# A change to a kernel

A Trainium2 kernel in raw Bass. Each change is traced through the code before it is run; then its result is given, and at the end why.

## The inputs

From the reference program:

~~~python
D_MODEL = 1024
BATCH = 1
SEQ = 256
DEPTH = 1
CHUNK = 64
Q_BLOCK = 128
DSA_HEADS = 8
DSA_HEAD_DIM = D_MODEL // DSA_HEADS
IDX_HEADS = 8
IDX_DIM = 64
IDX_TOPK_MAX = 256
GLA_HEADS = 4
GLA_DK = D_MODEL // 2 // GLA_HEADS
GLA_DV = D_MODEL // GLA_HEADS
GATE_RANK = 16
GATE_TAU = 16.0
N_EXPERTS = 32
TOP_K = 4
D_FF = D_MODEL
SWIGLU_LIMIT = 7.0
SWIGLU_ALPHA = 1.702
EXPERT_BLOCK = 128
EPS = 1e-6
IN_SIZES = (DSA_HEADS * DSA_HEAD_DIM, DSA_HEADS * DSA_HEAD_DIM, DSA_HEADS * DSA_HEAD_DIM,
            IDX_HEADS * IDX_DIM, IDX_DIM, IDX_HEADS,
            GLA_HEADS * GLA_DK, GLA_HEADS * GLA_DK, GLA_HEADS * GLA_DV, GLA_HEADS * GLA_DV,
            GATE_RANK, D_MODEL, D_MODEL)
IN_WIDTH = sum(IN_SIZES)
kernel_name = 'hybrid_dsa_gla_moe_adaln_block'
_drawn_inputs = setup_inputs
def setup_inputs(seed: int = 0) -> dict:
    key = jax.random.key(seed)
    ks = jax.random.split(key, 24)
    D = D_MODEL
    def nrm(k, shape, scale):
        return jax.random.normal(k, shape, jnp.float32) * scale
    return {
        'x': nrm(ks[0], (BATCH, SEQ, D), 1.0),
        'c': nrm(ks[1], (BATCH, D), 1.0),
        'w_ada': nrm(ks[2], (DEPTH, D, 6 * D), D ** -0.5),
        'b_ada': nrm(ks[3], (DEPTH, 6 * D), 0.02),
        'norm1_g': 1.0 + nrm(ks[4], (DEPTH, D), 0.02),
        'w_in': nrm(ks[5], (DEPTH, D, IN_WIDTH), D ** -0.5),
        'w_gate_lr': nrm(ks[6], (DEPTH, GATE_RANK, GLA_HEADS * GLA_DK), GATE_RANK ** -0.5),
        'b_gate': nrm(ks[7], (DEPTH, GLA_HEADS * GLA_DK), 0.1),
        'gla_norm_g': 1.0 + nrm(ks[8], (DEPTH, GLA_DV), 0.02),
        'w_branch_a': nrm(ks[9], (DEPTH, DSA_HEADS * DSA_HEAD_DIM, D), (DSA_HEADS * DSA_HEAD_DIM) ** -0.5),
        'w_branch_b': nrm(ks[10], (DEPTH, GLA_HEADS * GLA_DV, D), (GLA_HEADS * GLA_DV) ** -0.5),
        'w_out': nrm(ks[11], (DEPTH, D, D), D ** -0.5),
        'norm2_g': 1.0 + nrm(ks[12], (DEPTH, D), 0.02),
        'router_w': nrm(ks[13], (DEPTH, D, N_EXPERTS), D ** -0.5),
        'router_b': nrm(ks[14], (DEPTH, N_EXPERTS), 0.01),
        'w_gate_up': nrm(ks[15], (DEPTH, N_EXPERTS, D, 2 * D_FF), D ** -0.5),
        'b_gate_up': nrm(ks[16], (DEPTH, N_EXPERTS, 2 * D_FF), 0.02),
        'w_down': nrm(ks[17], (DEPTH, N_EXPERTS, D_FF, D), D_FF ** -0.5),
        'b_down': nrm(ks[18], (DEPTH, N_EXPERTS, D), 0.02),
        'final_g': 1.0 + nrm(ks[19], (D,), 0.02),
    }
def setup_inputs(seed=0):
    import zlib
    import numpy as np
    out = dict(_drawn_inputs(seed))
    spreads = {}
    factors = {'gla_norm_g': 3.889,
     'b_gate_up': 6.732,
     'b_down': 8.0,
     'final_g': 7.897,
     'router_b': 3.764}
    for name, (base, spread) in spreads.items():
        noise = np.random.default_rng([zlib.crc32(name.encode()), seed]).standard_normal(out[name].shape)
        drawn = base * np.exp(spread * noise) if base else spread * noise
        out[name] = __import__('jax').numpy.asarray(drawn.astype(out[name].dtype))
    for name, factor in factors.items():
        out[name] = (out[name] * factor).astype(out[name].dtype)
    return out
~~~

## The kernel

This version passes the check below. Parts that the changes do not touch are left out, as marked.

~~~python
import itertools
import math
from contextlib import ExitStack
import concourse.bass as bass
from concourse import mybir
F32 = mybir.dt.float32
I32 = mybir.dt.int32
BF16 = mybir.dt.bfloat16
ALU = mybir.AluOpType
ACT = mybir.ActivationFunctionType
AX = mybir.AxisListType
ds = bass.ds
P = 128
CHUNK = 64
EPS = 1e-6
IDX_DIM = 64
GATE_TAU = 16.0
TOP_K = 4
# ... lines 19 to 24 left out
SLOTS = 64
# ... lines 26 to 59 left out
def hybrid_block(nc, x, c, w_ada, b_ada, norm1_g, w_in, w_gate_lr, b_gate, gla_norm_g, w_branch_a, w_branch_b, w_out,
                 norm2_g, router_w, router_b, w_gate_up, b_gate_up, w_down, b_down, final_g, out):
    _, T, D = x.shape
    TT, KT = T // P, D // P
# ... lines 64 to 69 left out
    E = w_gate_up.shape[1]
    MAXB = E + T * TOP_K // SLOTS
# ... lines 72 to 84 left out
    with ExitStack() as ctx:
        KB = 1024
        base = 16512
        def sb(name, at_kb, shape, dt=F32):
            return nc.alloc_sbuf_tensor_at(name, shape, dt, offset=base + int(at_kb * KB))
        def sem(name):
            return ctx.enter_context(nc.semaphore(name))
# ... lines 92 to 112 left out
        h2 = sb("h2", 112, [P, TT, D])
# ... lines 114 to 136 left out
        sh2 = sb("sh2", 176, [P, D])
# ... lines 138 to 146 left out
        ones = sb("ones", 194.5, [P, P])
        before = sb("before", 195, [P, P])
# ... lines 149 to 181 left out
        rs = small("rs", [P, 8])
# ... lines 183 to 188 left out
        chosen = sb("chosen", 189, [P, TT, 3, E])
# ... lines 190 to 195 left out
        first_slot = small("first_slot", [P, TT])
        steps8 = small("steps8", [P, T // SLOTS])
        over = sb("over", 188.25, [P, E, T // SLOTS])
        rpart = sb("rpart", 98, [P, T])
        u0 = sb("u0", 128, [P, D])
# ... lines 201 to 204 left out
        table = small("table", [1, 2 * (MAXB + 1) + 2 * E + 1], I32)
        ends = [0, MAXB + 1, 2 * (MAXB + 1), 2 * (MAXB + 1) + E, 2 * (MAXB + 1) + 2 * E, 2 * (MAXB + 1) + 2 * E + 1]
        table_e, table_w, table_x, table_used, table_n = (table[0:1, a:b] for a, b in zip(ends, ends[1:]))
        sorts_row = small("sorts_row", [P, E])
        sorts_col = small("sorts_col", [3 * E, 1])
        place_of = small("place_of", [3 * E, E])
        key_row = sb("key_row", 187, [P, E])
        ranks = sb("ranks", 188, [P, TT, E])
# ... lines 213 to 222 stand in the diff
        expert_no = small("expert_no", [3 * E, 1])
        of_block = small("of_block", [3 * E, MAXB + 1])
        primer = small("primer", [P, 14])
        iota = small("iota", [P, SLOTS])
        warm = small("warm", [P, 2])
        param_rows = sb("param_rows", 144, [4 * KT + GH, P])
# ... lines 229 to 234 stand in the diff
        zrow = sb("zrow", 148.25, [1, 512], BF16)
        xg = sb("xg", 128, [P, 4, P])
        gx = sb("gx", 130, [P, 512])
        gcl = sb("gcl", 132, [P, 512])
# ... lines 239 to 242 left out
        sel = sb("sel", 144, [P, TT, SLOTS])
        chosen2 = sb("chosen2", 144.5, [P, TT, 2, SLOTS], BF16)
# ... lines 245 to 254 left out
        esel = sb("esel", 148, [3 * E, SLOTS], BF16)
        final = sb("final", 0, [P, TT, D])
        junk2 = sb("junk2", 132, [P, D])
        landing = [sb(f"landing{i}", at, [P, 2, 2048]) for i, at in enumerate((152, 168, 104))]
        fgl = sb("fgl", 152, [P, D])
        bank = [ctx.enter_context(nc.psum_tensor(f"bank{i}", [P, 512], F32)) for i in range(8)]
        sum_bank = [[bank[6], bank[7]], [bank[0], bank[1]]]
        gu_bank = [bank[4], bank[3]]
        x_bank, a_bank = bank[2], bank[5]
        tile_full = sem("tile_full")
        out_act = sem("out_act")
        out_dve = sem("out_dve")
        piece_in = [sem(f"piece_in{i}") for i in range(NP2)]
        x_in, wsm_in, wgl_in, late_in = (sem(n) for n in ("x_in", "wsm_in", "wgl_in", "late_in"))
        param_in, param_full, param_out = (sem(n) for n in ("param_in", "param_full", "param_out"))
        g2_in, fg_in, brow_in = sem("g2_in"), sem("fg_in"), sem("brow_in")
        modq_ready = sem("modq_ready")
        pool_step, dve_step, act_step = sem("pool_step"), sem("dve_step"), sem("act_step")
        consts_ready = sem("consts_ready")
        gain1_ready = sem("gain1_ready")
        csig_ready, silc_ready, xss_ready, xvar_ready, xroot_ready, xn_ready = (
            sem(n) for n in ("csig_ready", "silc_ready", "xss_ready", "xvar_ready", "xroot_ready", "xn_ready"))
        softp_ready, gsum_ready, gexp_ready, gdiff_ready, gdec_ready, kd_ready = (
            sem(n) for n in ("softp_ready", "gsum_ready", "gexp_ready", "gdiff_ready", "gdec_ready", "kd_ready"))
        rel_used, at_masked, s_ready = sem("rel_used"), sem("at_masked"), sem("s_ready")
        nmx_ready, exp_ready, prob_ready, gsig_ready = sem("nmx_ready"), sem("exp_ready"), sem("prob_ready"), sem("gsig_ready")
        oss_ready, ovar_ready, oroot_ready, yb_ready = (sem(n) for n in ("oss_ready", "ovar_ready", "oroot_ready", "yb_ready"))
        merged_ready, x2_ready, x2ss_ready, x2var_ready, x2root_ready, h2_ready = (
            sem(n) for n in ("merged_ready", "x2_ready", "x2ss_ready", "x2var_ready", "x2root_ready", "h2_ready"))
        ranks_ready, places_ready, wt_full, wt_out = (sem(n) for n in ("ranks_ready", "places_ready", "wt_full", "wt_out"))
        rneg_ready, rexp_ready, chosen_ready, wts_ready, tables_ready = (
            sem(n) for n in ("rneg_ready", "rexp_ready", "chosen_ready", "wts_ready", "tables_ready"))
        unit_landed = [sem(f"unit_landed{n}") for n in range(6)]
        gu_in = [sem(f"gu_in{j}") for j in range(8)]
# ... lines 289 to 296 stand in the diff
        part_ready = [sem(f"part{i}_ready") for i in range(3)]
        left_ready, gate_ready, esel_ready, wpart_ready, scaled_act, scaled_dve = (
            sem(n) for n in ("left_ready", "gate_ready", "esel_ready", "wpart_ready", "scaled_act", "scaled_dve"))
        sel_ready, gath_full, gx_out, gxT_full, xg_out = (
            sem(n) for n in ("sel_ready", "gath_full", "gx_out", "gxT_full", "xg_out"))
        selw_ready, selwT_full, selw_out = sem("selw_ready"), sem("selwT_full"), sem("selw_out")
        gu_full, gcl_ready, ucl_ready, sig_ready, gs_ready, act_ready = (
            sem(n) for n in ("gu_full", "gcl_ready", "ucl_ready", "sig_ready", "gs_ready", "act_ready"))
        actT_full, actT_out, y_full, y_out, sc_full = (
            sem(n) for n in ("actT_full", "actT_out", "y_full", "y_out", "sc_full"))
        numbers_ready, zrow_ready = sem("numbers_ready"), sem("zrow_ready")
        ident16_ready, ypart_ready = sem("ident16_ready"), [sem(f"ypart{i}_ready") for i in range(3)]
        yrest_ready = [sem(f"yrest{i}_ready") for i in range(3)]
        iota_ready, add_done, last_full = sem("iota_ready"), sem("add_done"), sem("last_full")
        fss_ready, fvar_ready, froot_ready, rs_ready, stored = (
            sem(n) for n in ("fss_ready", "fvar_ready", "froot_ready", "rs_ready", "stored"))
        def tile(name):
            return bank[5 if name in ("rt", "br") else NUMBER[name] % 8]
# ... lines 315 to 321 left out
        def wait_out(eng, name):
            eng.wait_ge(out_act if TAKER[name] == "A" else out_dve, OUT_COUNT[name])
        class Steps:
            def __init__(self, eng, own):
                self.eng, self.own, self.count, self.last = eng, own, {}, None
            def __call__(self, ins, signal=None):
                signal = signal or self.own
                ins.then_inc(signal, 1)
# ... lines 330 to 335 left out
        def _(sp):
            def load_expert_piece(e, j):
                if j < 8:
                    w = w_gate_up[0, e, (j // 2) * 2 * P:(j // 2 + 1) * 2 * P, :].rearrange("(p r) n -> p r n", r=2)
                    sp.dma_start(gu_slot[j][:], w[:, j % 2, :]).then_inc(gu_in[j], 16)
                else:
                    i = j - 8
                    w = w_down[0, e, (i // 2) * 4 * P:(i // 2 + 1) * 4 * P, :].rearrange("(p r) n -> p r n", r=4)
                    sp.dma_start(dn_slot[i][:], w[:, 2 * (i % 2):2 * (i % 2) + 2, :]).then_inc(dn_in[i], 16)
# ... lines 345 to 350 left out
            for n, (kind, i, last) in enumerate(PIECES):
                if n >= NP2:
                    wait_read(sp, PIECES[n - NP2][2])
                sp.dma_start(piece[n % NP2][:], piece_source(kind, i)).then_inc(piece_in[n % NP2], 16)
                if n == 3:
                    sp.dma_start(wsm[:, :, 0:96], columns(w_in, col["ki"], 96)).then_inc(wsm_in, 16)
                    sp.dma_start(wsm[:, :, 96:P], columns(w_in, col["lr"], 32)).then_inc(wsm_in, 16)
                if n == 4:
                    for i in range(2):
                        sp.dma_start(wgl[64 * i:64 * i + RANK, :], w_gate_lr[0, :, 2 * i * P:2 * (i + 1) * P]).then_inc(wgl_in, 16)
                if n == 7:
                    sp.dma_start(gng[:], gla_norm_g[0:1, :].to_broadcast([P, DV])).then_inc(late_in, 16)
                    sp.dma_start(wr[:], router_w[0].rearrange("(k p) n -> p k n", p=P)).then_inc(late_in, 16)
                    sp.dma_start(rb[:], router_b[0:1, :]).then_inc(late_in, 16)
                if kind in ("wa", "wb") and (kind, i) != ("wb", 1):
                    wait_tile(sp, "o3")
                    load_expert_piece(0, 8 + 2 * (kind == "wb") + i)
            last_users = [[last for n, (_, _, last) in enumerate(PIECES) if n % NP2 == q][-1] for q in range(NP2)]
            for q in (3, 0, 1, 2):
                wait_read(sp, last_users[q])
                load_expert_piece(0, 2 * q)
                load_expert_piece(0, 2 * q + 1)
                if q == 3:
                    wait_tile(sp, "wb3")
                    land(E - 1, 0)
            second_unit_in_place = [gu_in[1], gu_in[3], gu_in[5], gu_in[7], dn_in[1], dn_in[3]]
            wait_tile(sp, "rp1")
# ... lines 378 to 383 stand in the diff
                return sp.value_load(table_x[0:1, place:place + 1] if isinstance(place, int) else table_x[0:1, ds(place, 1)], min_val=0, max_val=E - 1)
            sp.wait_ge(gath_full, 1)
            sp.wait_ge(left_ready, TT)
            land(E - 1, 2)
            for n in range(3, 6):
                sp.wait_ge(second_unit_in_place[n - 3], 32)
                land(E - 1, n)
            sp.wait_ge(tables_ready, 1)
            def land_first_half(place):
                expert = expert_at(sp.snap(place + 1))
                for n in range(3):
                    sp.wait_ge(second_unit_in_place[n + 3], 16 * place + 16)
                    land(expert, n)
                return expert
            with sp.Fori(1, E - 2) as place:
                expert = land_first_half(place)
                for n in range(3, 6):
                    sp.wait_ge(second_unit_in_place[n - 3], 16 * place + 32)
                    land(expert, n)
            expert = expert_at(E - 1)
            for n in range(3):
                sp.wait_ge(second_unit_in_place[n + 3], 16 * (E - 1))
                land(expert, n)
            free = sp.value_load(table_used[0:1, E - 1:E], min_val=1, max_val=MAXB + 1)
            for j in range(6, 12):
# ... lines 409 to 413 left out
                sp.wait_ge(used, free)
                sp.dma_start(place, src).then_inc(there, 16)
            sp.wait_ge(second_unit_in_place[0], 16 * E)
            sp.dma_start(fgl[:], final_g.rearrange("(a n) -> a n", a=1).to_broadcast([P, D])).then_inc(fg_in, 16)
            for t, q in ((0, 0), (1, 0), (1, 1)):
                cols_ = slice(512 * q, 512 * q + 512)
                sp.wait_ge(scaled_dve if t else scaled_act, q + 1)
                sp.dma_start(out[0, t * P:(t + 1) * P, cols_], final[:, t, cols_]).then_inc(stored, 16)
            sp.wait_ge(stored, 32 * TT)
        @block.gpsimd
        def _(pool):
# ... lines 425 to 451 left out
            pool.dma_start(sc2g[:], norm2_g[0:1, :].to_broadcast([P, D])).then_inc(g2_in, 16)
# ... lines 453 to 455 left out
            for n, dst in ((2, gt1), (3, sh2), (4, fgb)):
                pool.dma_start(dst[:], b_ada[0:1, n * D:(n + 1) * D].to_broadcast([P, D])).then_inc(brow_in, 16)
# ... lines 458 to 464 left out
            pool.dma_start(shift_store[:], sh2[0:1, :]).then_inc(shift_out, 16)
            pool.wait_ge(shift_out, 16)
            pool.dma_start(shc[:], shift_store[0].rearrange("(k p) -> p k", p=P), allow_slow_non_contiguous=True).then_inc(shc_in, 16)
# ... lines 468 to 482 left out
            for i in range(3):
                group = sorts_col[E * i:E * (i + 1), :]
                for first, sign in ((-1, 1), (E - 2, -1)):
                    step.settle()
                    step(nc.gpsimd.affine_select(out=group, in_=group, compare_op=ALU.is_ge, fill=0.0, base=first,
                                                 pattern=[[0, 1]], channel_multiplier=sign))
            at = 0
            for first, n, apart in ((6, 5, 6), (3, 5, 6), (4, 5, 6), (7, 5, 6), (5, 5, 6), (2, 5, 6), (0, 2, 1)):
                step.settle()
                step(nc.gpsimd.iota(place_of[:, at:at + n], [[apart, n]], base=first, channel_multiplier=0,
# ... lines 493 to 495 left out
            step(nc.gpsimd.iota(slot_no[:], [[1, SLOTS]], base=1, channel_multiplier=0,
                                allow_small_or_imprecise_dtypes=True), numbers_ready)
            wait_out(pool, "ab7")
            pool.wait_ge(bd_in, 64)
            step.settle()
            step(nc.gpsimd.tensor_tensor(bd[:], bd[:], gt2q[:], ALU.mult), gate_ready)
# ... lines 502 to 511 stand in the diff
            for i in range(2):
                step.settle()
                step(nc.gpsimd.tensor_tensor(wrest[:], wrest[:] if i else wts[:], wparts[:, i, :, :], ALU.subtract))
# ... lines 515 to 524 left out
            copy_units(1, pool.value_load(first_used[0:1, 0:1], min_val=1, max_val=MAXB + 1), 12)
            pool.wait_ge(tables_ready, 1)
            with pool.Fori(2, E - 1) as e:
                copy_units(e, pool.value_load(table_used[0:1, ds(e, 1)], min_val=1, max_val=MAXB + 1), 12)
            copy_units(E - 1, pool.value_load(table_used[0:1, E - 1:E], min_val=1, max_val=MAXB + 1), 6)
        @block.scalar
        def _(act):
# ... lines 532 to 534 left out
            act.dma_start(param_rows[KT:3 * KT, :], b_ada[0, 0:2 * D].rearrange("(k p) -> k p", p=P)).then_inc(param_in, 16)
# ... lines 536 to 595 left out
            step(A(decay[:].rearrange("p h n -> p (h n)"), gsum[:].rearrange("p h n -> p (h n)"), ACT.Exp,
                   scale=1.0 / GATE_TAU), gdec_ready)
# ... lines 598 to 655 left out
            def take_T(dst, kind, i):
                t, half = divmod(i, 2)
                take(f"{kind}{i}", (dst[:, 4 * half:4 * half + 4, t * P:(t + 1) * P],
                                    tile(f"{kind}{i}")[:].rearrange("p (h q) -> p h q", h=4), ACT.Copy, {}))
# ... lines 660 to 670 left out
            def square_sum(t, cc):
                act.wait_ge(x2_ready, 2 * t + cc + 1)
                step.settle()
                step(A(junk[:], x2[t][cc][:], ACT.Square, accum_out=sq[:, 2 * cc + t:2 * cc + t + 1]), x2ss_ready)
            def norm_root(t):
                act.wait_ge(x2var_ready, t + 1)
                step(A(root[:, t:t + 1], sqe[:, t:t + 1], ACT.Sqrt), x2root_ready)
            def take_partial(t):
                take(f"rp{t}", (rpart[:, t * P:(t + 1) * P], tile(f"rp{t}")[:, 0:P], ACT.Copy, {}))
            def round_part(i, t):
                if i:
# ... lines 682 to 688 stand in the diff
            round_part(0, 0)
            square_sum(1, 0)
            round_part(1, 0)
            take_T(h2T, "hh", 2)
            take_T(h2T, "hh", 0)
            square_sum(1, 1)
            take_T(h2T, "hh", 1)
            norm_root(1)
# ... lines 697 to 706 stand in the diff
                step(A(eexp[:, t, :], lg[:, t, 0:E], ACT.Exp, bias=nr8[:, t:t + 1]), rexp_ready)
            round_part(0, 1)
            act.wait_ge(gath_full, 1)
            step(A(gx[:], x_bank[:], ACT.Copy), gx_out)
            act.wait_ge(gxT_full, 1)
            step(A(xg[:].rearrange("p j s -> p (j s)"), x_bank[:], ACT.Copy), xg_out)
            round_part(1, 1)
            act.wait_ge(wt_full, 1)
            A(wT[:], x_bank[:, 0:P], ACT.Copy).then_inc(wt_out, 1)
            act.wait_ge(tables_ready, 1)
            act.wait_ge(part_ready[2], TT)
            nb = act.value_load(table_n, min_val=E, max_val=MAXB)
            def act_block(g1_, g2_):
                act.wait_ge(gu_full, g1_)
                A(sig[:], gu_bank[0][:], ACT.Sigmoid, scale=ALPHA).then_inc(sig_ready, 1)
                if g2_ is not None:
                    act.wait_ge(gath_full, g2_)
                    A(gx[:], x_bank[:], ACT.Copy).then_inc(gx_out, 1)
                act.wait_ge(actT_full, g1_)
                A(actT[:].rearrange("p c s -> p (c s)"), a_bank[:], ACT.Copy).then_inc(actT_out, 1)
                if g2_ is not None:
                    act.wait_ge(gxT_full, g2_)
                    A(xg[:].rearrange("p j s -> p (j s)"), x_bank[:], ACT.Copy).then_inc(xg_out, 1)
# ... lines 730 to 732 left out
                A((selT if g2_ is not None else selwT)[:], gu_bank[0][:, 0:T], ACT.Copy).then_inc(selw_out, 1)
                if g2_ is not None:
                    for i in range(3):
                        act.wait_ge(yrest_ready[i], g1_)
                        A(ypart[i][:], a_bank[:], ACT.Copy).then_inc(ypart_ready[i], 1)
# ... lines 738 to 749 left out
            for q in range(2):
                cols_ = slice(512 * q, 512 * q + 512)
                step(A(final[:, 0, cols_], weighed[:, cols_], ACT.Copy, scale=rs[:, 0:1]), scaled_act)
            act.wait_ge(scaled_act, 2)
            act.dma_start(out[0, 0:P, 512:D], final[:, 0, 512:D]).then_inc(stored, 16)
        @block.vector
        def _(dve):
            V = nc.vector
            step = Steps(dve, dve_step)
            def chain(ins, signal=None):
                step(ins, signal)
                step.settle()
            def inverse_root(n, count, seen, var_ready, root_ready, first=0, done=None):
                c_ = slice(first, first + n)
                dve.wait_ge(*seen)
                chain(V.tensor_scalar(sqe[:, c_], sq[:, c_], 1.0 / count, EPS, ALU.mult, ALU.add), var_ready)
                dve.wait_ge(root_ready, 1 if n > 1 else first + 1)
                chain(V.reciprocal(rt_a[:, c_], root[:, c_]))
                chain(V.tensor_tensor(rt_b[:, c_], rt_a[:, c_], rt_a[:, c_], ALU.mult))
                chain(V.tensor_tensor(rt_b[:, c_], rt_b[:, c_], sqe[:, c_], ALU.mult))
                chain(V.tensor_scalar(rt_b[:, c_], rt_b[:, c_], -0.5, 1.5, ALU.mult, ALU.add))
                chain(V.tensor_tensor(rs[:, c_], rt_a[:, c_], rt_b[:, c_], ALU.mult), done)
# ... lines 772 to 820 left out
            for t in range(TT):
                first = 2 * t * CHUNK + CHUNK
# ... lines 823 to 843 left out
            def state(*numbers):
                for half, n in itertools.product(range(2), numbers):
# ... lines 846 to 849 left out
                    for j in range(2):
# ... lines 851 to 853 left out
                        signal = out_dve if j == 1 else None
# ... lines 855 to 917 left out
            def take_sum(r):
                cols_ = slice(512 * (r % 2), 512 * (r % 2) + 512)
# ... lines 920 to 926 left out
            def take_gate():
                wait_tile(dve, "ab7")
                step(V.tensor_tensor(gt2q[:], tile("ab7")[:], gt2b[:], ALU.add), out_dve)
# ... lines 930 to 934 left out
            def take_wb(i):
# ... lines 936 to 939 left out
                chain(V.tensor_tensor(m, m, tmp[:], ALU.add), merged_ready)
            def take_wo(i):
# ... lines 942 to 945 left out
                chain(V.tensor_tensor(x2[t][cc][:], xv, tmp[:], ALU.add), x2_ready)
                cols_ = slice(512 * cc, 512 * cc + 512)
                step(V.tensor_tensor(h2[:, t, cols_] if t else u0[:, cols_], x2[t][cc][:], sc2g[:, cols_], ALU.mult), u_ready)
# ... lines 949 to 960 stand in the diff
                dve.wait_ge(piece_in[n % NP2], 16 * (n // NP2 + 1))
                if r >= 2:
                    wait_tile(dve, f"ab{r - 2}")
                chain(V.tensor_scalar(dst[:], w[:, 0, :], csig[:, 0:1], None, ALU.mult))
                for k in range(1, KT):
                    chain(V.scalar_tensor_tensor(dst[:], w[:, k, :], csig[:, k:k + 1], dst[:], ALU.mult, ALU.add),
# ... lines 967 to 973 left out
            chain(V.tensor_scalar(bgu[:, D:2 * D], bgu[:, D:2 * D], 1.0, None, ALU.add))
            chain(V.tensor_copy(bias3[:], bgu[:]))
            chain(V.tensor_tensor(bgu[:], bgu[:], bias3[:], ALU.subtract))
# ... lines 977 to 980 left out
            chain(V.tensor_tensor(bgu[2 * E:3 * E, :], bgu[2 * E:3 * E, :], bias3[2 * E:3 * E, :], ALU.subtract))
# ... lines 982 to 1000 left out
            take_wo(2)
            take_gate()
            dve.wait_ge(row_full, 1)
# ... lines 1004 to 1016 stand in the diff
                step(V.memset(primer[:, n:n + 1], 0.0), s_)
            step(V.memset(selT[:], 0.0), selw_out)
            step(V.memset(ypart[2][:], 0.0), ypart_ready[2])
            step(V.memset(zrow[:], 0.0), zrow_ready)
            subtract_part(1, 0)
            dve.wait_ge(numbers_ready, 1)
            step(V.tensor_scalar(esel[:], ones[0:3 * E, 0:SLOTS], expert_no[:], None, ALU.is_gt), esel_ready)
# ... lines 1024 to 1026 left out
            def logits(t):
                wait_tile(dve, f"rl{t}")
                chain(V.scalar_tensor_tensor(lg[:, t, 0:E], tile(f"rl{t}")[:, 0:E], rs[:, t:t + 1], cb[:], ALU.mult, ALU.add), out_dve)
            def four_largest(t):
# ... lines 1031 to 1034 left out
                step(V.tensor_scalar(chosen[:, t, :, :], lgw[:, t:t + 1, 0:E].to_broadcast([P, 3, E]), GONE, None, ALU.is_equal),
                     chosen_ready)
            def router_weights(t):
                dve.wait_ge(rexp_ready, t + 1)
                step.settle()
                chain(V.scalar_tensor_tensor(wts[:, t, :], eexp[:, t, :], 1.0, chosen[:, t, 0, :], ALU.mult, ALU.mult,
                                             accum_out=rt_a[:, t:t + 1]))
                chain(V.reciprocal(rt_b[:, t:t + 1], rt_a[:, t:t + 1]))
                chain(V.tensor_scalar(wts[:, t, :], wts[:, t, :], rt_b[:, t:t + 1], None, ALU.mult))
                step(V.tensor_copy(wts4[:, :, t, :], wts[:, t, :].unsqueeze(1).to_broadcast([P, 2, E])), wts_ready)
            def chosen_of_slots(*slots):
                for t, slot in enumerate(slots):
# ... lines 1047 to 1053 stand in the diff
                step.settle()
                first_slots(t, ranks_)
            logits(0)
            four_largest(0)
            logits(1)
# ... lines 1059 to 1069 stand in the diff
            step(V.tensor_tensor(over[:], counts.unsqueeze(2).to_broadcast([P, E, T // SLOTS]),
                                 steps8[:].unsqueeze(1).to_broadcast([P, E, T // SLOTS]), ALU.is_gt))
            chain(V.tensor_reduce(blocks_col[:], over_col[:], AX.X, ALU.add))
            chain(V.tensor_reduce(blocks[:], over[:], AX.X, ALU.add))
            step(V.tensor_scalar(first_used[:], blocks[0:1, 0:1], 1.0, None, ALU.add), first_count_ready)
            step(V.tensor_copy(ranks[:].rearrange("p t e -> p (t e)"), tile("rt")[:, 0:TT * E]), out_dve)
            step(V.scalar_tensor_tensor(key_col[:], blocks_col[:], sorts_col[:], expert_no[:], ALU.mult, ALU.subtract))
            chain(V.tensor_tensor(key_row[:], blocks[:], sorts_row[:], ALU.mult))
            chain(V.tensor_tensor(key_row[:], key_row[:], iota[:, 0:E], ALU.subtract))
            step(V.tensor_scalar(blocks_w[:], ones[0:E, 0:3 * E], blocks_col[0:E, :], None, ALU.mult))
            chain(V.scalar_tensor_tensor(dump[:], key_row[0:3 * E, :], key_col[:], ones[0:3 * E, 0:E], ALU.is_gt, ALU.mult,
                                         accum_out=rank_col[:]))
            step(V.tensor_scalar(by_rank[:], iota[0:E, 0:E], rank_col[0:E, :], None, ALU.is_equal), ranks_ready)
            chain(V.scalar_tensor_tensor(dump[:], iota[0:3 * E, 0:E], rank_col[:], place_of[:], ALU.is_equal, ALU.mult,
# ... lines 1084 to 1090 stand in the diff
            step(V.tensor_scalar(started[:], iota[0:3 * E, 0:MAXB + 1], first_col[:], None, ALU.is_ge))
            chain(V.tensor_tensor(end_col[:], first_col[:], blocks_col[:], ALU.add))
            step(V.tensor_scalar(first1[:], first_col[:], 1.0, None, ALU.add))
            step(V.tensor_scalar(first_w[:], ones[0:E, :], first_col[0:E, :], None, ALU.mult))
# ... lines 1095 to 1100 stand in the diff
                ins.then_inc(sel_ready, 1)
            def weight_of_slots(one):
# ... lines 1103 to 1108 stand in the diff
                chain(V.scalar_tensor_tensor(slot_id[:, t, :], slot_id[:, t, :], 1.0, chosen[:, t, 0, :], ALU.add, ALU.mult))
            dve.wait_ge(wpart_ready, 1)
            weight_of_slots(wpart[:, 0:1, :])
            dve.wait_ge(gate_ready, 1)
            nb = dve.value_load(table_n, min_val=E, max_val=MAXB)
            def activation(g1_):
                dve.wait_ge(gu_full, g1_)
                V.tensor_scalar(gu_bank[1][:], gu_bank[1][:], LIMIT + 1.0, 1.0 - LIMIT, ALU.min, ALU.max).then_inc(ucl_ready, 1)
                dve.wait_ge(sig_ready, g1_)
                V.scalar_tensor_tensor(gcl[:], gu_bank[0][:], LIMIT, sig[:], ALU.min, ALU.mult).then_inc(gs_ready, 1)
                dve.wait_ge(gs_ready, g1_)
                dve.wait_ge(ucl_ready, g1_)
                V.scalar_tensor_tensor(act_t[:], gcl[:], GATE_MOST, gu_bank[1][:], ALU.min, ALU.mult).then_inc(act_ready, 1)
            def scale_y(into, after, signal):
                dve.wait_ge(y_full, after)
                dve.wait_ge(selw_out, after)
                V.scalar_tensor_tensor(into[:], a_bank[:], slot_w[:], gt2q[:], ALU.mult, ALU.mult).then_inc(signal, 1)
            with dve.Fori(0, dve.snap(nb - 1)) as g:
                g1_ = dve.snap(g + 1)
                e = dve.value_load(table_e[0:1, ds(g + 1, 1)], min_val=0, max_val=E - 1)
                dve.wait_ge(gath_full, g1_)
                dve.wait_ge(selw_ready, g1_)
                V.tensor_scalar(slot_no[:], slot_no[:], float(SLOTS), None, ALU.add).then_inc(iota_ready, 1)
# ... lines 1132 to 1135 left out
                V.tensor_scalar(esel[:], ones[0:3 * E, 0:SLOTS], of_block[:, ds(g + 1, 1)], None, ALU.mult).then_inc(esel_ready, 1)
# ... lines 1137 to 1139 left out
                for i in range(2):
                    dve.wait_ge(ypart_ready[i], dve.snap(g + 2))
                    V.tensor_tensor(a_bank[:], a_bank[:], ypart[i][:], ALU.subtract).then_inc(yrest_ready[i + 1], 1)
# ... lines 1143 to 1145 left out
            for t in range(TT):
                dve.wait_ge(last_full, t + 1)
                for q in range(2):
                    cols_ = slice(512 * q, 512 * q + 512)
# ... lines 1150 to 1152 left out
            for q in range(2):
                cols_ = slice(512 * q, 512 * q + 512)
# ... lines 1155 to 1158 left out
            for q in range(2):
                cols_ = slice(512 * q, 512 * q + 512)
# ... lines 1161 to 1163 left out
        def _(pe):
            M = nc.tensor.matmul
            filled = [0]
            def keep_busy(into, n):
                for _ in range(n):
                    M(into[:], bias3[:, 0:P], bias3[:, 0:512], start=True, stop=True)
            def begin(name):
                assert PLAN[filled[0]][0] == name, (PLAN[filled[0]][0], name)
                if filled[0] >= 8:
                    wait_out(pe, PLAN[filled[0] - 8][0])
                filled[0] += 1
                return tile(name)
# ... lines 1176 to 1218 left out
            nc.tensor.transpose(bank[7][:, 0:4 * KT + GH], param_rows[:], ident[0:4 * KT + GH, 0:4 * KT + GH]).then_inc(param_full, 1)
# ... lines 1220 to 1426 left out
            pe.wait_ge(shc_in, 16)
            ps = begin("hc")
            for k in range(KT):
                M(ps[0:1, 0:E], shc[:, k:k + 1], wr[:, k, :], start=(k == 0), stop=False)
            full(M(ps[0:1, 0:E], ones[0:1, 0:1], rb[:], start=False, stop=True))
            pe.wait_ge(merged_ready, 4)
            for t in range(TT):
                for c in range(2):
                    w = arrived("wo", c)
                    ps = begin(f"wo{2 * c + t}")
# ... lines 1437 to 1439 left out
                if t == 0:
                    add_gate_parts()
                    wait_out(pe, "hc")
                    M(tile("hc")[:, 64:64 + E], ones[0:1, :], rb2[:], start=True, stop=True).then_inc(row_full, 1)
            pe.wait_ge(late_in, 48)
            pe.wait_ge(bias3_ready, 1)
            pe.wait_ge(u_ready, 3)
            transposes("hh2", h2, 1, 0)
# ... lines 1448 to 1453 stand in the diff
                ps = begin(f"rp{t}")
                for r in range(2):
                    wait_out(pe, f"hh{2 * t + r}")
                    for q in range(4):
                        k = 4 * r + q
# ... lines 1459 to 1471 stand in the diff
                                              gx[:].rearrange("p (m i r) -> p m r i", m=2, r=2)[:, j // 2, j % 2, :], ident[:])
# ... lines 1473 to 1498 stand in the diff
            M(ps[:, 2 * E:3 * E], ones[:], chosen[:, 1, 0, :], start=False, stop=True)
            for t in range(TT):
                ins = M(ps[0:3 * E, 3 * E:3 * E + 1], chosen[:, t, :, :].rearrange("p c e -> p (c e)"), ones[:, 0:1],
                        start=(t == 0), stop=(t == TT - 1))
# ... lines 1503 to 1513 stand in the diff
                for (a, b), which, rows in zip(zip(ends, ends[1:]), (expert_no, place16, expert_no, first1, blocks_col),
                                               (of_block, of_block, by_place, by_place, ones)):
                    M(ps[0:1, a:b], which[0:E, :], rows[0:E, 0:b - a], start=True, stop=True)
                full(M(ps[:, 256:256 + E], first_w[:], ident[0:E, 0:E], start=True, stop=True))
            def weight_transposes():
                pe.wait_ge(wts_ready, TT)
                nc.tensor.transpose(x_bank[:, 0:P], wts4[:].rearrange("p q t e -> p (q t e)"), ident[:]).then_inc(wt_full, 1)
# ... lines 1521 to 1536 left out
            def gate_up(landed, g1_, beside={}):
                pe.wait_ge(xg_out, g1_)
                pe.wait_ge(esel_ready, g1_)
                pe.wait_ge(selw_out, g1_)
                for k in range(KT):
                    pe.wait_ge(gu_in[k], landed)
                    for u in range(2):
                        for q in range(2):
                            cols_ = slice(1024 * u + 512 * q, 1024 * u + 512 * q + 512)
                            ins = M(gu_bank[u][64 * q:64 * q + 64, :], xg[:, k % 4, 64 * (k // 4):64 * (k // 4) + 64],
                                    gu_slot[k][:, cols_], start=(k == 0), stop=(k == KT - 1))
                    ins.then_inc(gu_used[k] if k < KT - 1 else gu_full, 1)
                    if k == 0:
                        for u in range(2):
                            for q in range(2):
                                cols_ = slice(1024 * u + 512 * q, 1024 * u + 512 * q + 512)
                                M(gu_bank[u][64 * q:64 * q + 64, :], esel[:], bias3[:, cols_], start=False, stop=False)
                    if k in beside:
                        beside[k]()
            def next_rows(g2_):
# ... lines 1557 to 1564 left out
                ins.then_inc(gath_full, 1)
            def down(landed, g1_, g2_):
# ... lines 1567 to 1572 left out
                for t in range(TT):
                    M(gu_bank[0][:, t * P:(t + 1) * P], chosen2[:, t, :, :].rearrange("p a s -> p (a s)"), ident16[:], start=True, stop=True)
                for t in range(TT):
                    ins = M(gu_bank[0][:, T:T + 3], chosen2[:, t, :, :].rearrange("p a s -> p (a s)"), wtcol[:, 3 * t:3 * t + 3],
# ... lines 1577 to 1582 left out
                if g2_ is not None:
                    pe.wait_ge(gx_out, g2_)
                    gather_transposes(x_bank)
                scatter(1).then_inc(sc_full, 1)
                pe.wait_ge(actT_out, g1_)
                for f in range(KT):
                    if f % 2 == 0:
                        pe.wait_ge(dn_in[f // 2], landed)
                    for q in range(2):
                        ins = M(a_bank[64 * q:64 * q + 64, :], actT[:, f % 4, 64 * (f // 4):64 * (f // 4) + 64],
# ... lines 1593 to 1601 stand in the diff
                pe.wait_ge(part_ready[i], TT)
            wait_out(pe, "te")
            wait_out(pe, "rt")
            pe.wait_ge(wt_out, 1)
            pe.wait_ge(gate_ready, 1)
            with pe.Fori(0, pe.snap(nb - 1)) as g:
# ... lines 1608 to 1613 left out
                gate_up(landed_next, g2_)
# ... lines 1615 to 1635 left out
~~~

## The check

Each version is built for the chip and then run in the instruction-level simulator with its race detector on. The run must end, and the outputs must be finite and agree with the reference within bounds. A version can fail by a data race, a semaphore race, a deadlock, NaN or inf, wrong values, a read of memory that it has not written, or a refusal by the build. The simulator fills memory that was never written with NaN and refuses most reads of bytes that still belong to an earlier tile.

## Change 1, to the kernel above

~~~diff
--- before.py
+++ after.py
@@ -213,10 +213,10 @@
         dump = sb("dump", 188.75, [3 * E, E])
         over_col = sb("over_col", 187.25, [3 * E, T // SLOTS])
         by_rank = sb("by_rank", 149.25, [E, E])
-        blocks_w = sb("blocks_w", 132, [E, 3 * E])
-        first_w = sb("first_w", 132.5, [E, P])
-        by_place = sb("by_place", 133, [E, E])
-        started = sb("started", 133.25, [3 * E, MAXB + 1])
+        blocks_w = sb("blocks_w", 98, [E, 3 * E])
+        first_w = sb("first_w", 98.5, [E, P])
+        by_place = sb("by_place", 98.375, [E, E])
+        started = sb("started", 99.75, [3 * E, MAXB + 1])
         blocks_col, key_col, rank_col, place_col, place16, first_col, first1, end_col = (
             sb(n, 149.375 + i / 32, [3 * E, 1]) for i, n in enumerate(
                 ("blocks_col", "key_col", "rank_col", "place_col", "place16", "first_col", "first1", "end_col")))
@@ -229,6 +229,7 @@
         gt2q = sb("gt2q", 149.75, [P, 512])
         pick = sb("pick", 151.75, [P, TT, SLOTS], BF16)
         part = [sb(f"part{i}", at, [P, TT, D], BF16) for i, at in enumerate((120, 124, 190))]
+        rows1 = sb("rows1", 132, [P, D])
         left = [sb("left0", 132, [P, D]), sb("left1", 138, [P, D])]
         slot_no = sb("slot_no", 146.5, [P, SLOTS])
         weighed = sb("weighed", 140, [P, D])
@@ -289,8 +290,8 @@
         dn_in = [sem(f"dn_in{j}") for j in range(4)]
         bgu_in, bd_in = sem("bgu_in"), sem("bd_in")
         first_count_ready = sem("first_count_ready")
-        u_ready, row_full, row_out, rank0_full, rank1_full, sel0_ready, shift_out, shc_in, rs1_ready, scaled_ready, added_ready = (
-            sem(n) for n in ("u_ready", "row_full", "row_out", "rank0_full", "rank1_full", "sel0_ready", "shift_out", "shc_in", "rs1_ready", "scaled_ready", "added_ready"))
+        u_ready, row_full, row_out, rank0_full, rank1_full, sel0_ready, shift_out, shc_in, added_ready = (
+            sem(n) for n in ("u_ready", "row_full", "row_out", "rank0_full", "rank1_full", "sel0_ready", "shift_out", "shc_in", "added_ready"))
         gu_used = [sem(f"gu_used{j}") for j in range(8)]
         dn_used = [sem(f"dn_used{j}") for j in range(3)]
         bias3_ready = sem("bias3_ready")
@@ -378,6 +379,7 @@
             load_expert_piece(0, 11)
             sp.wait_ge(h2_ready, 2)
             sp.wait_ge(added_ready, 2)
+            sp.wait_ge(gath_full, 1)
             sp.wait_ge(gate_ready, 1)
             land(E - 1, 1)
             def expert_at(place):
@@ -502,10 +504,6 @@
             wait_tile(pool, "wo3")
             for i in range(2):
                 step(nc.gpsimd.memset(ypart[i][:], 0.0), ypart_ready[i])
-            for half in range(2):
-                cols_ = slice(512 * half, 512 * half + 512)
-                pool.wait_ge(scaled_ready, half + 1)
-                nc.gpsimd.tensor_tensor(h2[:, 1, cols_], h2[:, 1, cols_], sh2[:, cols_], ALU.add).then_inc(added_ready, 1)
             pool.wait_ge(wts_ready, TT)
             wparts = wpart[:].rearrange("p e (t i) -> p i t e", i=3)
             step(nc.gpsimd.tensor_copy(wparts[:, 0, :, :], wts[:]))
@@ -682,7 +680,7 @@
                     act.wait_ge(left_ready, t + 1)
                 else:
                     act.wait_ge(added_ready if t else h2_ready, 2)
-                step(A(part[i][:, t, :], left[t][:] if i else h2[:, t, :], ACT.Copy), part_ready[i])
+                step(A(part[i][:, t, :], left[t][:] if i else rows1[:] if t else h2[:, 0, :], ACT.Copy), part_ready[i])
             square_sum(0, 0)
             square_sum(0, 1)
             norm_root(0)
@@ -697,10 +695,6 @@
             take_T(h2T, "hh", 3)
             take_partial(0)
             take_partial(1)
-            act.wait_ge(rs1_ready, 1)
-            for half in range(2):
-                cols_ = slice(512 * half, 512 * half + 512)
-                A(h2[:, 1, cols_], h2[:, 1, cols_], ACT.Copy, scale=rs[:, 1:2]).then_inc(scaled_ready, 1)
             step(A(warm[:, 1:2], ident[:, 0:1], ACT.Exp))
             for t in range(TT):
                 act.wait_ge(rneg_ready, t + 1)
@@ -949,12 +943,11 @@
             def norm_scale(t):
                 dve.wait_ge(x2ss_ready, 2 * t + 2)
                 chain(V.tensor_tensor(sq[:, t:t + 1], sq[:, t:t + 1], sq[:, TT + t:TT + t + 1], ALU.add))
-                inverse_root(1, D, (x2ss_ready, 2 * t + 2), x2var_ready, x2root_ready, first=t,
-                             done=rs1_ready if t else None)
-            def first_rows():
+                inverse_root(1, D, (x2ss_ready, 2 * t + 2), x2var_ready, x2root_ready, first=t)
+            def normed_rows(t, into, raw, signal):
                 for half in range(2):
                     cols_ = slice(512 * half, 512 * half + 512)
-                    step(V.scalar_tensor_tensor(h2[:, 0, cols_], u0[:, cols_], rs[:, 0:1], sh2[:, cols_], ALU.mult, ALU.add), h2_ready)
+                    step(V.scalar_tensor_tensor(into[:, cols_], raw[:, cols_], rs[:, t:t + 1], sh2[:, cols_], ALU.mult, ALU.add), signal)
             def weigh(r):
                 n = PIECE_NO["ada", 4 + r]
                 w, dst = piece[n % NP2], modq[r % 2]
@@ -1004,13 +997,13 @@
             step(V.tensor_copy(cb[:], tile("hc")[:, 64:64 + E]), row_out)
             step.settle()
             norm_scale(0)
-            first_rows()
+            normed_rows(0, h2[:, 0, :], u0, h2_ready)
             def subtract_part(i, t):
                 dve.wait_ge(part_ready[i], t + 1)
                 if i:
                     step(V.tensor_tensor(part[2][:, t, :], left[t][:], part[1][:, t, :], ALU.subtract), part_ready[2])
                 else:
-                    chain(V.tensor_tensor(left[t][:], h2[:, t, :], part[0][:, t, :], ALU.subtract), left_ready)
+                    chain(V.tensor_tensor(left[t][:], rows1[:] if t else h2[:, 0, :], part[0][:, t, :], ALU.subtract), left_ready)
             take_wo(1)
             subtract_part(0, 0)
             for n, s_ in enumerate(gu_used + dn_used + [y_full]):
@@ -1047,7 +1040,7 @@
                     V.tensor_scalar(chosen2[:, t, :, :], slot_no[:].unsqueeze(1).to_broadcast([P, 2, SLOTS]), slot, None, ALU.is_equal)
             def first_slots(t, ranks_):
                 chain(V.scalar_tensor_tensor(first_slot[:, t:t + 1], ranks_, 1.0, chosen[:, t, 0, 0:1], ALU.add, ALU.mult))
-                V.tensor_scalar(sel[:, t, :], slot_no[:], first_slot[:, t:t + 1], None, ALU.is_equal).then_inc(
+                V.tensor_scalar(sel[:, t, :], slot_no[:], first_slot[:, t:t + 1], rs[:, t:t + 1], ALU.is_equal, ALU.mult).then_inc(
                     sel_ready if t else sel0_ready, 1)
             def choose_slots(t, rank_full, ranks_):
                 dve.wait_ge(rank_full, 1)
@@ -1059,11 +1052,7 @@
             choose_slots(0, rank0_full, bank[4][:, 0:1])
             four_largest(1)
             choose_slots(1, rank1_full, bank[3][:, 0:1])
-            router_weights(0)
-            router_weights(1)
-            chosen_of_slots(first_slot[:, 0:1], first_slot[:, 1:2])
-            dve.wait_ge(added_ready, 2)
-            subtract_part(0, 1)
+            normed_rows(1, rows1, h2[:, 1, :], added_ready)
             wait_tile(dve, "rt")
             counts, counts_col = tile("rt")[:, TT * E:TT * E + E], tile("rt")[0:3 * E, (TT + 1) * E:(TT + 1) * E + 1]
             chain(V.tensor_tensor(over_col[:], counts_col.to_broadcast([3 * E, T // SLOTS]), steps8[0:3 * E, :], ALU.is_gt))
@@ -1084,7 +1073,7 @@
                                          accum_out=place_col[:]))
             step(V.tensor_scalar(by_place[:], iota[0:E, 0:E], place_col[0:E, :], None, ALU.is_equal))
             chain(V.tensor_scalar(place16[:], place_col[:], 16.0, 16.0, ALU.mult, ALU.add))
-            subtract_part(1, 1)
+            subtract_part(0, 1)
             wait_tile(dve, "br")
             chain(V.scalar_tensor_tensor(dump[:], place_of[:], place_col[:], tile("br")[0:3 * E, 4 * E:5 * E], ALU.is_lt, ALU.mult,
                                          accum_out=first_col[:]), out_dve)
@@ -1095,6 +1084,9 @@
             step.settle()
             step(V.scalar_tensor_tensor(of_block[:], iota[0:3 * E, 0:MAXB + 1], end_col[:], started[:], ALU.is_lt, ALU.mult),
                  places_ready)
+            router_weights(0)
+            router_weights(1)
+            chosen_of_slots(first_slot[:, 0:1], first_slot[:, 1:2])
             def select(e):
                 for t in range(TT):
                     ins = V.tensor_scalar(pick[:, t, :], slot_no[:], slot_id[:, t, ds(e, 1)], None, ALU.is_equal)
@@ -1103,6 +1095,7 @@
                 V.tensor_copy(wtcol[:], one.rearrange("p a b -> p (a b)")).then_inc(selw_ready, 1)
             wait_tile(dve, "te")
             chain(V.tensor_copy(table[:], tile("te")[0:1, 0:ends[5]]), tables_ready)
+            subtract_part(1, 1)
             for t in range(TT):
                 chain(V.scalar_tensor_tensor(slot_id[:, t, :], tile("te")[:, 256:256 + E], float(SLOTS), ranks[:, t, :],
                                              ALU.mult, ALU.add), out_dve if t == 1 else None)
@@ -1448,6 +1441,8 @@
             pe.wait_ge(row_out, 1)
             transposes("hh0", u0, None, 0)
             transposes("hh1", u0, None, 1)
+            wait_out(pe, "wo2")
+            keep_busy(bank[7], 4)
             pe.wait_ge(u_ready, 4)
             transposes("hh3", h2, 1, 1)
             for t in range(TT):
@@ -1459,13 +1454,18 @@
                         ins = M(ps[32 * q:32 * q + 32, 0:P], wr[:, k, :], h2T[:, k, t * P:(t + 1) * P], start=(r == 0), stop=(r == 1))
                 full(ins)
                 ps = begin(f"rl{t}")
+                keep_busy(ps, 2)
                 wait_out(pe, f"rp{t}")
                 full(M(ps[:, 0:E], rpart[:, t * P:(t + 1) * P], stack[:], start=True, stop=True))
             def gather(into, t):
                 for q in range(2):
-                    ins = M(into[64 * q:64 * q + 64, :], sel[:, t, :], h2[:, t, 512 * q:512 * q + 512],
+                    cols_ = slice(512 * q, 512 * q + 512)
+                    ins = M(into[64 * q:64 * q + 64, :], sel[:, t, :], h2[:, 1, cols_] if t else u0[:, cols_],
                             start=(t == 0), stop=(t == TT - 1))
                 return ins
+            def shift_rows(into):
+                for q in range(2):
+                    M(into[64 * q:64 * q + 64, :], ones[0:1, 0:SLOTS], sh2[0:1, 512 * q:512 * q + 512], start=False, stop=False)
             def gather_transposes(into):
                 for j in range(4):
                     ins = nc.tensor.transpose(into[:, j * P:(j + 1) * P],
@@ -1473,26 +1473,19 @@
                 ins.then_inc(gxT_full, 1)
             def zero_sums(t, q):
                 M(sum_bank[t][q][:], zrow[0:1, 0:P], zrow[:], start=True, stop=False)
-            pe.wait_ge(zrow_ready, 1)
-            zero_sums(0, 0)
-            zero_sums(0, 1)
-            zero_sums(1, 1)
             pe.wait_ge(chosen_ready, 1)
             M(bank[4][:, 0:E], before[:], chosen[:, 0, 0, :], start=True, stop=True).then_inc(rank0_full, 1)
-            wait_out(pe, "rl0")
-            zero_sums(1, 0)
             M(bank[3][:, 0:E], ones[:], chosen[:, 0, 0, :], start=True, stop=False)
+            ps = begin("rt")
+            wait_out(pe, "hh1")
+            M(ps[:, 0:E], before[:], chosen[:, 0, 0, :], start=True, stop=True)
+            M(ps[:, E:3 * E], ones[:], chosen[:, 0, 0:2, :], start=True, stop=False)
             wait_out(pe, "rl1")
-            pe.wait_ge(h2_ready, 2)
             pe.wait_ge(sel0_ready, 1)
             gather(x_bank, 0)
             pe.wait_ge(chosen_ready, 2)
             M(bank[3][:, 0:E], before[:], chosen[:, 1, 0, :], start=False, stop=True).then_inc(rank1_full, 1)
-            ps = begin("rt")
-            wait_out(pe, "hh1")
-            M(ps[:, 0:E], before[:], chosen[:, 0, 0, :], start=True, stop=True)
-            M(ps[:, E:3 * E], ones[:], chosen[:, 0, 0:2, :], start=True, stop=False)
-            pe.wait_ge(added_ready, 2)
+            shift_rows(x_bank)
             pe.wait_ge(sel_ready, 1)
             gather(x_bank, 1).then_inc(gath_full, 1)
             M(ps[:, E:2 * E], before[:], chosen[:, 1, 0, :], start=False, stop=False)
@@ -1503,11 +1496,14 @@
             full(ins)
             pe.wait_ge(gx_out, 1)
             gather_transposes(x_bank)
+            pe.wait_ge(zrow_ready, 1)
+            for t in range(TT):
+                for q in range(2):
+                    zero_sums(t, q)
             def rank_blocks():
                 ps = begin("br")
                 pe.wait_ge(ranks_ready, 1)
                 full(M(ps[0:3 * E, 4 * E:5 * E], blocks_w[:], by_rank[:], start=True, stop=True))
-                weight_transposes()
             def block_tables():
                 ps = begin("te")
                 pe.wait_ge(places_ready, 1)
@@ -1593,9 +1589,8 @@
                                 dn_slot[f // 2][:, f % 2, 512 * q:512 * q + 512], start=(f == 0), stop=(f == KT - 1))
                     if f % 2 == 1:
                         ins.then_inc(dn_used[f // 2] if f < KT - 1 else y_full, 1)
-            keep_busy(gu_bank[0], 3)
             pe.wait_ge(ident16_ready, 1)
-            gate_up(16, 1, {0: rank_blocks, 2: block_tables})
+            gate_up(16, 1, {0: rank_blocks, 2: block_tables, 4: weight_transposes})
             pe.wait_ge(tables_ready, 1)
             nb = pe.value_load(table_n, min_val=E, max_val=MAXB)
             for i in range(3):
~~~

### Trace

1. The hunks in order:
 - `blocks_w`, `first_w`, `by_place`, `started` move to 98, 98.5, 98.375, 99.75 KiB.
 - `rows1` is new at 132.
 - Semaphores `rs1_ready`, `scaled_ready` go.
 - SP gains a `gath_full` wait before `land(E - 1, 1)`.
 - Pool loses its add into `h2[:, 1]`.
 - ACT's `round_part(0, 1)` reads `rows1`, and ACT loses its in-place scaling.
 - DVE gets `normed_rows`. `subtract_part` reads `rows1`. `sel` gains a factor `rs`. `router_weights` and the `subtract_part` calls move later.
 - PE gains `keep_busy` on bank 7 and on the `rl` tiles. The gather reads raw `u0` and `h2[:, 1]`. `shift_rows` is added. `rt` starts earlier, `zero_sums` moves later, and `weight_transposes` moves to k=4. One `keep_busy` is removed.

2. Space of the moved buffers, with E = 32 and MAXB = 32 + 1024/64 = 48. `blocks_w` is 96·4 = 384 B, 98 to 98.375. `by_place` is 128 B, to 98.5. `first_w` is 512 B, to 99.0. `started` is 49·4 = 196 B, 99.75 to about 99.94. The four do not overlap each other. `rpart` holds 98 to 99. Can DVE overwrite it while PE reads it? Its last read is `full(M(ps[:, 0:E], rpart[:, t * P:(t + 1) * P], ...))` for rl1, and DVE's `logits(1)` waits for that tile before any of these writes. That line closes it. What else may lie near 99.75 is in lines left out.

3. `rows1` at 132 to 136 shares bytes with `left0`. `left0` is read by ACT's `round_part(1, 0)` and DVE's `subtract_part(1, 0)`. The latter begins `dve.wait_ge(part_ready[i], t + 1)` with i=1, so ACT has finished, and DVE's own read precedes several settled chains before `normed_rows(1, ...)`. At the other end, `gcl` (132 to 134) is written after `subtract_part(0, 1)`, which waited `part_ready[0]` ≥ 2 and so saw ACT finish reading. `left1` at 138 is clear. Every `rows1` byte is written by the two halves before `added_ready` reaches 2, which ACT waits for. No stale or unwritten read appears.

4. Is the arithmetic the same? `u0` is x2·sc2g for t=0 and `h2[:, 1]` is the same product for t=1, no longer scaled in place. `sel` is now (slot equal)·rs[p], so the gather gives rs·u per chosen row, and `shift_rows` adds `sh2[0:1]` times ones. The former row was u·rs + sh2, so chosen slots agree. Empty slots now hold sh2 instead of zero. They are finite, and their weights come from `chosen2`, which is zero there, so they add nothing. `rs[:, 1:2]` is settled before `logits(1)` uses it. Both pointer scalars are fp32, as the Trainium skill requires of two scalars in one Vector instruction to share a dtype.

5. PSUM accumulation in bank 2: `gather(x_bank, 0)` has start=True for each 64-partition half, `shift_rows` has start=False, `gather(x_bank, 1)` has stop=True. The rank matmul between goes to bank 3. The Trainium skill says a start clears only its bank and the quadrants written, so each half keeps its sum. Rank in bank 3 stays one open group with nothing else in that bank.

6. Lost waits. `h2_ready` before the gather is gone, but the gather reads `u0`, covered by `u_ready` ≥ 3 and 4. `gx` (130 to 132) and `xg` (128 to 130) lie over `u0`. ACT writes them after `gath_full` and `gxT_full`, which follow the gather on PE, whose matmuls complete in order by the skill. PE's read of `sh2` follows `shc_in`, which descends from a DMA that read finished `sh2`.

7. `sh2` at 176 lies in `landing1` (168 to 184). `sp.wait_ge(gath_full, 1)` now precedes `land(E - 1, 1)` and covers `shift_rows`; `added_ready` 2 covers `normed_rows(1)`. `h2` lies in `landing2`. Its landing waits `left_ready` 2, which comes after all h2 readers on DVE and ACT, and `gath_full` for PE.

8. Banks, from the begins: hh2=3, hh0=4, hh1=5, hh3=6, rp0=7, rl0=0, rp1=1, rl1=2, which fits the guard `wait_out(pe, "hh1")` before rt in bank 5. Bank 7's prior tile is wo0, or wo2 if the left-out gate code begins a tile. `wait_out(pe, "wo2")` covers both, as DVE takes wo2 no earlier than wo0. `keep_busy(ps, 2)` follows `begin`, which waits for the older tenant, and the later start=True overwrites columns 0:E before `full`. `bias3` is waited for earlier.

9. `zero_sums` now has no `wait_out(pe, "rl0")`. Bank 0 is free, since rl1's wait on the DVE count also covers rl0. Banks 7 and 1 were covered by the rp waits, and bank 6 by hh3's wait in rp.

10. Can the reordered engines lock?
 - DVE `choose_slots(0)` needs `rank0_full`, which needs only `chosen_ready` 1.
 - PE's `wait_out(pe, "rl1")` is met by `logits(1)`, before that.
 - `choose_slots(1)` needs `rank1_full`, after `sel0_ready` and `chosen_ready` 2; both are issued.
 - `subtract_part(0, 1)` needs `part_ready[0]` 2, from ACT after `added_ready` 2 and the two `rneg_ready`.
 - `br` comes in k=0, needing `ranks_ready`, already signalled. `te` at k=2 needs `places_ready`, which needs br only.
 - `weight_transposes` at k=4 needs `wts_ready` 2, signalled after `places_ready` with no PE wait between.
 - ACT reaches `wt_full` after `round_part(1, 1)`, whose `left_ready` 2 precedes br. DVE's `subtract_part(1, 1)` needs only that ACT copy.
 - Pool waits `wts_ready`, then signals `wpart_ready`, which DVE awaits later. No cycle remains.

11. x_bank at k=4: ACT finished reading it, as `gate_up` waited `xg_out` 1, and PE waits `wt_out` before the loop. rt's second start=True in bank 5 covers columns E:3E after 0:E is complete, so its bit clearing costs nothing. `added_ready` now has DVE as its only incrementer, 2 in total, matching its waits. `out_dve` order rl0, rl1, rt, br, te is unchanged.

12. Late `router_weights` extends the life of `eexp`, whose address is in lines left out; nothing printed overwrites it.

13. The riskiest new access is the gather and shift from `u0` and `sh2`, whose bytes are reused soon after. The `gath_full` waits on ACT and SP close it. No printed line yields a fault, so the forecast is that the version passes, with the unseen addresses as the remaining doubt.

Verdict before the run: it passes the check (chance of passing: 83 in 100).

### Result

The version passed the check. It also gave the right result on a Trainium2 chip.

## Why change 1 passed

A near version read memory that it had not written, or went out of bounds:

~~~text
RuntimeError: Attempt to read data for sbuf tensor rows1_217 (id: 174) accessed memory that's potentially conflicting with
  - blocks_w_194 (line 89, 
~~~

From that version to this one:

~~~diff
--- before.py
+++ after.py
@@ -214,8 +214,8 @@
         over_col = sb("over_col", 187.25, [3 * E, T // SLOTS])
         by_rank = sb("by_rank", 149.25, [E, E])
-        blocks_w = sb("blocks_w", 132, [E, 3 * E])
-        first_w = sb("first_w", 132.5, [E, P])
-        by_place = sb("by_place", 133, [E, E])
-        started = sb("started", 133.25, [3 * E, MAXB + 1])
+        blocks_w = sb("blocks_w", 98, [E, 3 * E])
+        first_w = sb("first_w", 98.5, [E, P])
+        by_place = sb("by_place", 98.375, [E, E])
+        started = sb("started", 99.75, [3 * E, MAXB + 1])
         blocks_col, key_col, rank_col, place_col, place16, first_col, first1, end_col = (
             sb(n, 149.375 + i / 32, [3 * E, 1]) for i, n in enumerate(
~~~

The place most easily broken is the new `rows1 = sb("rows1", 132, [P, D])`, 4 KiB per partition from 132 to 136. In the old layout `blocks_w` (132), `first_w` (132.5), `by_place` (133) and `started` (133.25) lie inside that range.

`rows1` now lives long: `normed_rows(1, rows1, ...)` writes it before the block tables, and `subtract_part(0, 1)` reads it only after `blocks_w` and `by_place` have been written. With the four at 132 to 133.5, `V.tensor_scalar(blocks_w[:], ...)` would overwrite `rows1` before that read.

The near version keeps the four at 132, and its message names exactly this pair: a read of `rows1` over bytes that conflict with `blocks_w`. The rule comes from the message, with the check's 'most reads': most reads may not touch bytes since written under another tensor's name.

The line that keeps it right is `blocks_w = sb("blocks_w", 98, [E, 3 * E])`, with its three neighbours. From 98 to 99 `blocks_w`, `by_place` and `first_w` share bytes with `rpart`, whose last PE read is the rl1 matmul; `started`, at 99.75, lies past its end. DVE's `logits(1)` waits for that tile before DVE writes any of them. The message is cut after `blocks_w`; that `by_place` would follow is likely.

The trace in hindsight. Steps 2 and 3 decided it: step 2 closed the move onto `rpart` through `logits(1)`, and step 3 the life of `rows1` against `left0` and `gcl`. Neither said that the old addresses would have collided with `rows1`, which is why the move is there. The sizes recount: 384, 128, 512 and 196 bytes, with MAXB 48.

Step 8 is partly a guess: the bank numbers rest on the left-out plan, and "if the left-out gate code begins a tile" is left open. Steps 2 and 12 leave the unseen neighbours near 99.75 and the address of `eexp` open; the simulator's pass settles both for the checker. The chip's right result agrees but does not prove every order.

To carry over. When a change gives a longer life to a buffer at a fixed address, list every other tensor whose byte range overlaps it and check that none is written between its first write and last read; for the tensors moved away, check the last reader at the new address.
